# A change to a kernel

A Trainium2 kernel in raw Bass. Each change is traced through the code before it is run; then its result is given, and at the end why.

## The inputs

From the reference program:

~~~python
D_MODEL = 2048
BATCH = 1
SEQ = 256
DEPTH = 1
DEC_BATCH = 8
DEC_SEQ = 1
PAST_LEN = 2048
PAGE_SIZE = 128
S5_WIDTH = D_MODEL // 2
S5_GROUP = 16
S5_GROUPS = S5_WIDTH // S5_GROUP
S5_STATE = 64
HG_WIDTH = D_MODEL // 2
HG_HEAD_DIM = 128
HG_HEADS = HG_WIDTH // HG_HEAD_DIM
HG_CHUNK = 64
SPLIT_SIZES = (S5_WIDTH, HG_WIDTH, HG_WIDTH, HG_WIDTH, HG_WIDTH, D_MODEL, D_MODEL)
IN_COLS = sum(SPLIT_SIZES)
SPLIT_POINTS = tuple(np.cumsum(SPLIT_SIZES)[:-1].tolist())
N_GROUPS = 4
EXPERTS_PER_GROUP = 8
N_EXPERTS = N_GROUPS * EXPERTS_PER_GROUP
TOP_K = 2
D_EXPERT = 256
PLE_DIM = 256
DEEPNORM_ALPHA = (2 * DEPTH) ** 0.25
DEEPNORM_BETA = (8 * DEPTH) ** -0.25
LN_EPS = 1e-5
RMS_EPS = 1e-6
DT_MIN = 1e-3
DT_MAX = 1e-1
kernel_name = "s5_hgrn2_gated_parallel_hiermoe_decoder_step"
F32 = jnp.float32
~~~

The reference program's inputs, by name, type and shape:

~~~text
x_prompt: float32 [1, 256, 2048]
x_sample: float32 [8, 1, 2048]
p_prompt: float32 [1, 1, 256, 256]
p_sample: float32 [1, 8, 1, 256]
state_s5_re: float32 [1, 8, 64, 64]
state_s5_im: float32 [1, 8, 64, 64]
state_hgrn: float32 [1, 8, 8, 128, 128]
w_in: float32 [1, 2048, 9216]
s5_lambda_re: float32 [1, 64, 64]
s5_lambda_im: float32 [1, 64, 64]
s5_log_dt: float32 [1, 64]
s5_b_re: float32 [1, 64, 64, 16]
s5_b_im: float32 [1, 64, 64, 16]
s5_c_re: float32 [1, 64, 16, 64]
s5_c_im: float32 [1, 64, 16, 64]
s5_d: float32 [1, 1024]
s5_w_glu: float32 [1, 1024, 1024]
hg_lower_bounds: float32 [1, 1024]
hg_norm_gain: float32 [1, 128]
w_branch_a: float32 [1, 1024, 2048]
w_branch_b: float32 [1, 1024, 2048]
w_out: float32 [1, 2048, 2048]
ln1_gain: float32 [1, 2048]
ln1_bias: float32 [1, 2048]
w_group_router: float32 [1, 2048, 4]
b_group_router: float32 [1, 4]
w_expert_router: float32 [1, 2048, 32]
b_expert_router: float32 [1, 32]
w_exp_gate: float32 [1, 32, 2048, 256]
w_exp_up: float32 [1, 32, 2048, 256]
w_exp_down: float32 [1, 32, 256, 2048]
w_ple_proj: float32 [1, 256, 2048]
w_ple_gate: float32 [1, 2048, 2048]
ln2_gain: float32 [1, 2048]
ln2_bias: float32 [1, 2048]
~~~

## The kernel

This version passes the check below. Parts that the changes do not touch are left out, as marked.

~~~python
from contextlib import ExitStack
import numpy as np
import concourse.bass as bass
from concourse import mybir
F32 = mybir.dt.float32
F32R = mybir.dt.float32r
I32 = mybir.dt.int32
U32 = mybir.dt.uint32
ALU = mybir.AluOpType
ACT = mybir.ActivationFunctionType
AX_X = mybir.AxisListType.X
P = 128
D = 2048
# ... lines 14 to 24 left out
NEXP = GROUPS * EPG
# ... lines 26 to 28 left out
FIXED = 8
WIDE = 12
PAIRS = [[2 * g, 2 * g + 1] for g in range(NEXP // 2)]
QUADS = [[WIDE + 4 * g + i for i in range(4)] for g in range((NEXP - WIDE) // 4)]
PLANS = [[[0, 1, 2, 3], [4, 5, 6, 7]] + QUADS[:2] + PAIRS[4:6] + QUADS[2:]] + [PAIRS] * 4
BLOCKS = [[[0, 1], [2, 3], [4, 5], [6, 7], [8]]] + [[[2 * b, 2 * b + 1] for b in range(len(PAIRS) // 2)]] * 4
# ... lines 35 to 40 left out
TOK = [(0, 128), (128, 128), (256, 8)]
# ... lines 42 to 73 left out
def build(nc, t, outs):
# ... lines 75 to 78 left out
    R_Z = R_XT + KD * NT * 4
# ... lines 80 to 83 left out
    R_AR = R_HI + RH * 8192
    assert R_AR + 59776 <= end
    used_const = [R_CONST]
    def at(name, off, shape, dt=F32):
        return nc.alloc_sbuf_tensor_at(name, shape, dt, offset=off)
# ... lines 89 to 96 left out
    ident = const("ident", [P, 128])
# ... lines 98 to 104 left out
    masks_at = used_const[0]
# ... lines 106 to 126 left out
    U = at("U", R_Z, [P, KW, NT])
    Q = at("Q", R_Z + ZSZ, [P, KW, NT])
    FG = at("FG", R_Z + 2 * ZSZ, [P, KW, NT])
    IV = at("IV", R_Z + 3 * ZSZ, [P, KW, NT])
    G = at("G", R_Z + 4 * ZSZ, [P, KW, NT])
# ... lines 132 to 141 left out
    BBT = at("BBT", R_AR + 32768, [P, 2, KW, 128])
    CT = at("CT", R_AR + 40960, [P, 2, KW, 128])
# ... lines 144 to 201 left out
    atok = at("atok", R_Z, [P, 3, D])
# ... lines 203 to 209 left out
    outh = at("outh", R_AR + 16384, [P, 2, 512], F32R)
    outl = at("outl", R_AR + 20480, [P, 2, 512], F32R)
    Xg = at("Xg", R_Z + 24576, [P, KD, 256])
    mslot = [at(f"mslot{n}", off, [P, 2048]) for n, off in enumerate(
        [R_GAB + 8192 * q for q in range(4)] + [R_RAW + 8192 * q for q in range(4)] + [R_HI, R_HI + 8192] +
        [R_Z + 8192 * (q + 1) for q in range(EXTRA)])]
# ... lines 216 to 221 stand in the diff
    rowhi = at("rowhi", xs_at, [16, 256], F32R)
    rowlo = at("rowlo", xs_at + 1024, [16, 256], F32R)
    pick = at("pick", fin_at, [16, 16], F32R)
    ynorm = at("ynorm", R_GAB, [P, 3, D])
# ... lines 226 to 282 left out
    with ExitStack() as ctx:
        def sem(name):
            return ctx.enter_context(nc.semaphore(name))
        bank = [ctx.enter_context(nc.psum_tensor(f"bank{n}", [P, 512], F32)) for n in range(8)]
# ... lines 287 to 296 left out
        acc_read = [sem(f"bank{m}_read") for m in range(4)]
        sig_ready = sem("sigmoid_ready")
        misc_ready = sem("side_bank_ready")
        misc_read = {b: sem(f"side_bank{b}_read") for b in range(8)}
# ... lines 301 to 321 left out
        h_fin, h_done = sem("hg_final"), sem("hg_done")
        hpre, stat_done = sem("h_pre_ready"), sem("stats_taken")
        ln_var, ln_sq, ln_nmr = sem("variance"), sem("deviation"), sem("ln_scalars")
        gained = sem("gained")
# ... lines 326 to 331 stand in the diff
        r_exp, r_exp2 = sem("group_exp"), sem("expert_exp")
        gm_neg, e_diff = sem("group_max"), sem("expert_diff")
        comb_ready = sem("weights_ready")
        oh_ready, sel_ready, flag_ready = sem("groups_chosen"), sem("selection_ready"), sem("flag_ready")
# ... lines 336 to 342 left out
        out_high, out_low = sem("expert_out_high"), sem("expert_out_low")
# ... lines 344 to 363 left out
        for tau in range(NST):
            s5_at.setdefault(int(s5_time(tau) + 1e-6), []).append(tau)
        S5_END = int(s5_time(NST - 1)) + 1
        fin_at = {}
        for i in range(NST // 2):
            fin_at.setdefault(min(int(s5_time(2 * i + 1) + 1.5), S5_END), []).append(i)
        s5_pe = {}
        for i in range(NST // 2):
            events = [(s5_time(2 * i) - 0.5, "in", i)]
            if i < NST // 2 - 1:
                events.append((s5_time(2 * i + 2) + 0.25, "out", i))
            for when, what, pair in events:
                s5_pe.setdefault(int(4 * when + 1e-6), []).append((when, what, pair))
        hg_at = {}
        steps = [(at_, p) for p, at_ in enumerate([0, 1, 1.75, 2.5, 3.25, 4, 4.75, 5.25, 5.75, 6.25])]
        for hh in range(HG):
            steps += [(6.5 + 0.75 * hh, ("outer", hh)), (7.0 + 0.75 * hh, ("sample", hh)),
                      (7.5 + 0.75 * hh, ("turn", hh))]
        steps += [(10.0, "mean"), (10.5, "norm")]
        hg_quarter = {}
        for hg in range(2):
            for at_, p in sorted(steps, key=lambda x: x[0]):
                when = S5_END + 1 + (at_ + 11 * hg) * (N_GLU - S5_END - 1) / 22
                hg_at.setdefault(int(when), []).append((hg, p))
                hg_quarter[hg, p] = int(4 * when) % 4
        misc = {}
        uses = {b: 0 for b in range(8)}
        first_group = [sum(len(p) for p in PLANS[:rnd]) for rnd in range(len(PLANS))]
        first_block = [sum(len(b) for b in BLOCKS[:rnd]) for rnd in range(len(BLOCKS))]
        def block_of(rnd, g):
            for blk, groups in enumerate(BLOCKS[rnd]):
                if g in groups:
                    return blk, groups.index(g), g == groups[-1]
# ... lines 397 to 400 left out
        def ple_places(cb, kqs):
            for kq in kqs:
                m_at["pg", cb, kq] = len(m_size)
                m_size.append(16)
            if 3 in kqs:
                m_at["pp", cb] = len(m_size)
                m_size.append(16)
        def pieces(rnd, g):
            return ((0, 2), (2, 3), (3, 4)) if (rnd, g) == (0, len(PLANS[0]) - 1) else ((0, 2), (2, 4))
        def down_places(rnd, g):
            for h in range(len(pieces(rnd, g))):
                for i in range(len(PLANS[rnd][g])):
                    m_at["d", rnd, g, h, i] = len(m_size)
                    m_size.append(16)
        for rnd, plan in enumerate(PLANS):
            for g, experts in enumerate(plan):
                for s in range(4):
                    for i in range(len(experts)):
                        m_at["g", rnd, g, s, i] = len(m_size)
                        m_size.append(32)
# ... lines 421 to 427 left out
        def m_landed(eng, c):
            eng.wait_ge(m_land[lane(c)], sum(m_size[x] for x in range(c + 1) if lane(x) == lane(c)))
        def gate_up_done(eng, rnd, g):
            eng.wait_ge(m_used, m_at["g", rnd, g, 3, len(PLANS[rnd][g]) - 1] + 1)
# ... lines 432 to 437 stand in the diff
            return x.rearrange("p (k f) -> p k f", k=KD)
        def by_feature(x):
            return x.rearrange("p (k f) -> p f k", k=KD)
        def side_read(eng, name):
            n, b, use = misc[name]
            eng.wait_ge(misc_read[b], use)
        def summed(eng, blk, m):
            if m < 3:
                eng.wait_ge(acc_ready, 3 * blk + m + 1)
                return
            for b0, n0, kqs in ((BLK_O, N_O, 4), (BLK_BA, N_BA, 2), (BLK_BB, N_BB, 2),
                                (BLK_GLU, N_GLU, 2), (BLK_IN, N_IN, 4)):
                if blk >= b0:
                    eng.wait_ge(chunk_used, n0 + kqs * (blk - b0 + 1))
# ... lines 452 to 454 left out
        def _(pe):
            ring = [0, 1, 2, 3, 4, 5, 6, 7]
            def side(name):
                b = ring[0]
                ring.append(ring.pop(0))
                uses[b] += 1
                misc[name] = (len(misc), b, uses[b])
                if uses[b] > 1:
                    pe.wait_ge(misc_read[b], uses[b] - 1)
                return bank[b]
            def stored(name):
                side_read(pe, name)
            def mm(out, w, x, start, stop):
                return nc.tensor.matmul(out, w, x, start=start, stop=stop)
# ... lines 469 to 473 left out
            for k in range(KD):
# ... lines 475 to 477 left out
                for tt, (t0, tn) in enumerate(TOK):
                    last = nc.tensor.transpose(b[:, t0:t0 + tn], xtok[0:tn, tt, k * 128:(k + 1) * 128],
                                               ident[0:tn, 0:tn])
                last.then_inc(misc_ready, 1)
            ring[:] = [4, 5, 6, 7]
            for b in range(4):
                pe.wait_ge(misc_read[b], uses[b])
            def dense_chunk(n, blk, nk, kq, last_kq, xh, xl, xraw, slot, hslot, ahead=None):
                for m in range(4):
# ... lines 487 to 490 left out
                    for k in range(nk):
                        cols = slice(k * 512 + m * 128, k * 512 + (m + 1) * 128)
                        first, stop = kq == 0 and k == 0, last_kq and k == nk - 1
                        kx = kq * nk + k
                        if xh is None:
                            ins = mm(bank[m][:, 0:NT], raw[:, slot, cols], xraw[:, kx], first, stop)
                        else:
                            ins = mm3(bank[m][:, 0:NT], hi[:, hslot, cols], lo[:, slot, cols],
# ... lines 499 to 502 left out
            def s5_in(i):
                if i >= 1:
                    pe.wait_ge(bu_read, 2 * i)
                for ri in range(2):
                    for tau in (2 * i, 2 * i + 1):
                        k, j = divmod(tau, 4)
                        rows = slice(32 * j, 32 * j + 32)
                        last = mm(bank[4 + tau % 2][:, ri * T:(ri + 1) * T], BBT[rows, ri, k, :],
# ... lines 511 to 535 left out
            def hgrn(hg, p):
                H0 = hg * HG
                what, hh = p if isinstance(p, tuple) else (p, None)
                if p == 0:
                    if hg:
                        ring[:] = [6, 7]
                        for b in (4, 5):
                            pe.wait_ge(misc_read[b], uses[b])
# ... lines 544 to 556 left out
                if p in range(8):
# ... lines 558 to 561 left out
                    for hp in range(2):
# ... lines 563 to 565 left out
                        for q in range(4):
                            hh, c = 2 * hp + q // 2, q % 2
                            cs = slice(c * 128, (c + 1) * 128)
# ... lines 569 to 601 left out
                if what == "sample":
# ... lines 603 to 609 left out
                    for s in range(NB):
                        rows = slice(32 * (s % 4), 32 * (s % 4) + 32)
# ... lines 612 to 635 left out
            for c in range(N_GLU):
# ... lines 637 to 676 left out
                if c == 11:
                    ring[:] = [6, 7]
                    for b in (4, 5):
                        pe.wait_ge(misc_read[b], uses[b])
# ... lines 681 to 728 left out
            pe.wait_ge(misc_read[7], uses[7])
# ... lines 730 to 772 left out
            def fixed_counts():
                b = side("fixed")
                pe.wait_ge(oh_ready, 2)
                for tt, (t0, tn) in enumerate(TOK):
                    cs = slice(tt * FIXED, (tt + 1) * FIXED)
# ... lines 778 to 783 left out
            def counts():
                b = side("rank")
                pe.wait_ge(oh_ready, 3)
                for tt, (t0, tn) in enumerate(TOK):
                    cs = slice(tt * NEXP, (tt + 1) * NEXP)
# ... lines 789 to 794 left out
            downs = [0]
            ples = [0]
            def banks_free(m):
                if downs[0]:
                    pe.wait_ge(out_low, 4 * downs[0] - 3 + m)
# ... lines 800 to 817 left out
            def ple_projection(cb):
                c = m_at["pp", cb]
                m_landed(pe, c)
                for m in range(4):
                    pe.wait_ge(ple_sig, 4 * cb + m + 1)
                    for k in range(2):
                        last = mm(bank[m][:, 0:NT], mslot[lane(c)][:, k * 512 + m * 128:k * 512 + (m + 1) * 128],
# ... lines 825 to 829 left out
            def ple_tokens(cb):
                pe.wait_ge(ple_mul, 4 * cb + 4)
                for tt, (t0, tn) in enumerate(TOK):
                    b = side(("ple", cb, tt))
                    for q in range(4):
                        last = nc.tensor.transpose(b[0:tn, q * 128:(q + 1) * 128], plebuf[:, q, t0:t0 + tn],
                                                   ident[:, :])
                    last.then_inc(misc_ready, 1)
            stored("p0")
            stored("p1")
# ... lines 840 to 843 left out
            def rest(j):
                for tt, (t0, tn) in enumerate(TOK):
                    b = side(("rest", j, tt))
                    for q in range(4):
                        last = nc.tensor.transpose(b[0:tn, q * 128:(q + 1) * 128], HT[:, 4 * j + q, t0:t0 + tn],
                                                   ident[:, :])
                    last.then_inc(misc_ready, 1)
            def slots(rnd, g):
                ne = len(PLANS[rnd][g])
                blk, half, _ = block_of(rnd, g)
                cols, buf = slice(half * 128, (half + 1) * 128), blk % 2
                sel = [selm[:, buf, 0, cols].bitcast(F32), selm[:, buf, 1, cols].bitcast(F32),
                       sels[0:NB, buf, cols].bitcast(F32)]
                b = side(("st", rnd, g))
                for tt, (t0, tn) in enumerate(TOK):
                    last = nc.tensor.transpose(b[:, t0:t0 + tn], sel[tt], ident[0:tn, 0:tn])
# ... lines 860 to 862 left out
                for tt, (t0, tn) in enumerate(TOK):
                    e0 = PLANS[rnd][g][0]
# ... lines 865 to 881 left out
            def spread_scalars():
                pe.wait_ge(diag_ready, 1)
                for i in range(2):
                    b = side(("spread", i))
                    for tt, (t0, tn) in enumerate(TOK):
                        last = mm(b[:, t0:t0 + tn], ones[0:tn, :], diag[0:tn, i, t0:t0 + tn], True, True)
                    last.then_inc(misc_ready, 1)
            def scatter(rnd, g, nb):
                if nb == 0:
                    stored(("st", rnd, g))
                pe.wait_ge(out_low, 4 * (first_group[rnd] + g) + nb + 1)
                for tt, (t0, tn) in enumerate(TOK):
# ... lines 894 to 908 stand in the diff
                    mm(banks[tt][0:tn, :], SelT[:, g % 2, t0:t0 + tn], outl[:, nb % 2, :], False,
                       True).then_inc(misc_ready, 1)
            def gate_up(rnd, g, between):
                ne = len(PLANS[rnd][g])
                width = 128 // ne
                blk, place_in_block, _ = block_of(rnd, g)
                if place_in_block == 0 and (rnd, g) != (0, 0):
                    for u in range(5, 8):
                        stored(("ga", rnd, blk, u))
                if first_group[rnd] + g:
                    pe.wait_ge(hid_done, first_group[rnd] + g)
                else:
                    pe.wait_ge(misc_read[4], uses[4])
                for s in range(4):
                    slot = [m_at["g", rnd, g, s, i] for i in range(ne)]
                    if (rnd, g) == (0, 0):
                        for u in FIRST_GATHER[s]:
                            gather(0, 0, u)
                        stored(("ga", 0, 0, 2 * s))
                        stored(("ga", 0, 0, 2 * s + 1))
                    for i in range(ne):
                        m_landed(pe, slot[i])
                    for k in range(4):
                        kx = 4 * s + k
                        for i in range(ne):
                            rows = slice(width * i, width * (i + 1))
                            x = place_in_block * 128 + width * i
                            w = mslot[lane(slot[i])].rearrange("p (i k f) -> p k i f", k=4, i=2)
                            last = mm(bank[4][rows, :].rearrange("p (i f) -> p i f", i=2),
                                      Xg[:, kx, x:x + width], w[:, k], kx == 0, kx == 15)
# ... lines 939 to 952 stand in the diff
                    for nb in range(n0, n1):
                        banks_free(nb)
                        for j in range(2):
# ... lines 956 to 969 stand in the diff
                for j in range(2):
                    last = nc.tensor.transpose(b[:, j * 128:(j + 1) * 128], hid[:, j * 128:(j + 1) * 128],
                                               ident[:, :])
                last.then_inc(misc_ready, 1)
            def expert_round(rnd):
                groups = len(PLANS[rnd])
                if rnd == 0:
                    ring[:] = [5, 6, 7]
# ... lines 978 to 980 left out
                for g in range(groups):
                    nxt = next_block(rnd, g)
                    def between(s):
                        if g >= 2 and s < 2:
                            scatter(rnd, g - 2, 2 * s)
                            scatter(rnd, g - 2, 2 * s + 1)
# ... lines 987 to 997 left out
                        if (rnd, g, s) == (0, groups - 1, 3):
                            norm_rows(0)
                        if rnd == 0 and g in PLE_AT:
                            for kq in PLE_SLICE.get(s, ()):
                                ple_gate(PLE_AT[g], kq)
# ... lines 1003 to 1008 stand in the diff
                        ple_tokens(PLE_AT[g])
# ... lines 1010 to 1019 stand in the diff
                    b = side(("row", again, r))
                    for q in range(2):
                        one = pick[:, 2 * r + q:2 * r + q + 1].to_broadcast([16, 128])
                        mm(b[:, q * 256:(q + 1) * 256], one, rowhi[:, :], True, False)
                        last = mm(b[:, q * 256:(q + 1) * 256], one, rowlo[:, :], False, True)
# ... lines 1025 to 1028 left out
                pe.wait_ge(f_spread, again + 1)
                mm(b[:, 0:2], ssel[:, :], sscal[:, :], True, True).then_inc(misc_ready, 1)
            expert_round(0)
            spread_sample_scalars(0)
# ... lines 1033 to 1038 stand in the diff
                spread_sample_scalars(1)
        @block.sync
        def _(sp):
            cc = t["consts"]
# ... lines 1043 to 1058 left out
            sp.dma_start(ident[:, :], cc[:, C_ID:C_ID + 128]).then_inc(s_id, 16)
            for i, cs in enumerate((slice(0, D // 4), slice(D // 4, D // 2), slice(D // 2, D))):
                sp.dma_start(xtok[:, 0:2, cs], t["x_prompt"][0][:, cs].rearrange("(t p) d -> p t d", p=P)).then_inc(
                    s_x[i], 32)
                sp.dma_start(xtok[0:NB, 2, cs], t["x_sample"].rearrange("b a d -> (b a) d")[:, cs]).then_inc(
# ... lines 1064 to 1101 left out
            def expert_round(rnd):
                plan = PLANS[rnd]
# ... lines 1104 to 1107 left out
                def gate_up_load(g, s):
                    for i in range(len(plan[g])):
                        c = m_at["g", rnd, g, s, i]
                        slot_free(c)
                        for half, name in enumerate(("w_exp_gate", "w_exp_up")):
                            src = t[name][0, expert(g, i)].rearrange("o (p k) f -> p (o k) f", p=P)
                            dst = mslot[lane(c)][:, 1024 * half:1024 * (half + 1)]
                            sp.dma_start(dst.rearrange("p (k f) -> p k f", k=4),
                                         src[:, 4 * s:4 * s + 4, :]).then_inc(m_land[lane(c)], 16)
                def down_load(g):
                    for h, (n0, n1) in enumerate(pieces(rnd, g)):
                        for i in range(len(plan[g])):
# ... lines 1120 to 1122 left out
                            dst = mslot[lane(c)][:, 0:1024 * (n1 - n0)]
# ... lines 1124 to 1138 left out
            def store_rows(again):
                sp.wait_ge(f_turned, again + 1)
                sp.dma_start(srows[:, :], atok[0:NB, 2, :]).then_inc(f_small, 16)
                for tt, (t0, tn) in enumerate(TOK[0:2]):
                    dst = outs[0][0, t0:t0 + tn, :]
                    for half in range(2):
                        cs = slice(1024 * half, 1024 * (half + 1))
                        sp.wait_ge(f_out, 5 * again + 2 * tt + half + 1)
                        sp.dma_start(dst[:, cs], ynorm[0:tn, tt, cs]).then_inc(y_out, 16)
# ... lines 1148 to 1160 left out
        def _(pool):
# ... lines 1162 to 1195 left out
            for h in range(HEADS):
# ... lines 1197 to 1199 left out
                if h + 2 < HEADS:
                    pool.wait_ge(misc_ready, misc[("os", hg, hh)][0] + 1)
# ... lines 1202 to 1231 left out
            for tt in range(3):
                nc.gpsimd.memset(atok[:, tt, :], 0.0).then_inc(zeroed, 1)
# ... lines 1234 to 1236 left out
            pool.wait_ge(misc_ready, misc["ple", 3, 2][0] + 1)
# ... lines 1238 to 1243 left out
        def _(act):
            def side(name):
                n, b, use = misc[name]
                act.wait_ge(misc_ready, n + 1)
                return bank[b], misc_read[b]
            for k in range(KD):
                b, read = side(("x", k))
                nc.scalar.activation(XH[:, k, :], b[:, 0:NT], ACT.Copy).then_inc(xh_done, 1)
            act.wait_ge(landed[0], 16)
            for half in range(2):
                cs = slice(1024 * half, 1024 * (half + 1))
                nc.scalar.activation(hi[:, 0, cs], raw[:, 0, cs], ACT.Copy).then_inc((hi_first, hi_done)[half], 1)
            act.wait_ge(s_par, 48)
            nc.scalar.activation(dtn[:, :], dtn[:, :], ACT.Exp).then_inc(dt_exp, 1)
            def high(n):
# ... lines 1259 to 1263 left out
                nc.scalar.activation(hi[:, s % RH, :], raw[:, n % RD, :], ACT.Copy).then_inc(hi_done, 1)
            def hgrn(hg, p):
                what, hh = p if isinstance(p, tuple) else (p, None)
                if p == 0:
                    for c in range(2):
                        b, read = side(("v", hg, c))
                        nc.scalar.activation(vtok[:, c].rearrange("p h v -> p (h v)"), b[:, :],
                                             ACT.Copy).then_inc(read, 1)
                    act.wait_ge(h_zero, 2)
                    for name, dst, quads in (("sv", svq, (0, 64)), ("sk", skq, (0, 32))):
                        b, read = side((name, hg))
                        for r0 in quads:
                            nc.scalar.activation(dst[r0:r0 + NB, :], b[0:NB, :], ACT.Copy).then_inc(h_kvh, 1)
                if p == 8:
                    for c in range(2):
                        b, read = side(("k", hg, c))
                        nc.scalar.activation(ktok[:, c].rearrange("p h v -> p (h v)"), b[:, :],
                                             ACT.Copy).then_inc(read, 1)
                if p == 9:
                    b, read = side(("S", hg, 0))
                    nc.scalar.activation(S0[:, :, :].rearrange("p h v -> p (h v)"), b[:, :],
                                         ACT.Copy).then_inc(read, 1)
                if what == "sample":
# ... lines 1287 to 1290 left out
                    nc.scalar.activation(osam[:, hh % 2, :], b[:, 0:256], ACT.Copy).then_inc(read, 1)
# ... lines 1292 to 1299 left out
            def bulk(xh, xraw, ready):
                act.wait_ge(*ready)
                nc.scalar.activation(xh, xraw, ACT.Copy).then_inc(a_hi, 1)
            for c in range(N_GLU):
# ... lines 1304 to 1316 left out
                if c == 5 or c == 6:
                    for ri in range(2):
                        for half in range(2):
                            b, read = side((c, ri, half))
                            dst = (BBT, CT)[c - 5][:, ri, half * 4:half * 4 + 4, :].rearrange("p k n -> p (k n)")
                            nc.scalar.activation(dst, b[:, :], ACT.Copy,
                                                 scale=-1.0 if c == 6 and ri else 1.0).then_inc(read, 1)
                if c == 7:
                    b, read = side("s")
                    nc.scalar.activation(sT[:, :, :].rearrange("p r n -> p (r n)"), b[:, :], ACT.Copy).then_inc(
                        read, 1)
                for i in fin_at.get(c, []):
                    act.wait_ge(xt_ready, 2 * i + 2)
                    nc.scalar.activation(fin[:, :, 2 * i:2 * i + 2],
                                         xpair[i % 2][:, :, :, T - 1].rearrange("p t r -> p r t"),
                                         ACT.Copy).then_inc(fin_read, 1)
# ... lines 1333 to 1343 left out
                if c % 4 == 3:
                    for m in range(4):
# ... lines 1346 to 1353 left out
                        dst = (U, Q, FG, IV, G)[z][:, j] if z < 5 else (
                            GA[:, J - 5 * KW] if J < 5 * KW + KD else GB[:, J - 5 * KW - KD])
                        func = {0: ACT.Copy, 1: ACT.Silu, 3: ACT.Copy, 4: ACT.Silu}
                        nc.scalar.activation(dst, src, func[z] if z in func else ACT.Sigmoid).then_inc(
                            acc_read[m], 1)
            bulk(YBH[:, :, :], G[:, :, :], (h_done, 1))
            for n in range(N_GLU, N_END):
# ... lines 1361 to 1368 left out
                if n < N_BB and n % 2 == 1:
                    blk, b0 = (n - N_GLU) // 2, BLK_GLU
                    for m in range(4):
# ... lines 1372 to 1374 left out
                        nc.scalar.activation(sigtmp[:, k % 2, :], bank[m][:, 0:NT], ACT.Sigmoid).then_inc(
                            sig_ready, 1)
                if n == N_O:
                    for k in range(2):
                        b, read = side(f"p{k}")
                        nc.scalar.activation(pT[:, k, :], b[:, 0:NT], ACT.Copy).then_inc(read, 1)
                def to_htok(j):
                    for tt, (t0, tn) in enumerate(TOK):
                        b, read = side(("h", j, tt))
                        act.wait_ge(stat_done, 3 * j + tt + 1)
                        nc.scalar.activation(by_feature(htok[0:tn, tt, :])[:, 32 * j:32 * j + 32, :],
                                             b[0:tn, :].rearrange("p (f k) -> p f k", k=KD),
                                             ACT.Copy).then_inc(read, 1)
# ... lines 1388 to 1392 left out
                if n == N_END - 1:
                    to_htok(3)
                    act.wait_ge(logT_done, 1)
                    nc.scalar.activation(logT[:, :], bank[7][0:36, 0:NT], ACT.Copy).then_inc(logT_read, 1)
# ... lines 1397 to 1399 left out
                    for n, tt in enumerate(NORM_ORDER):
                        tn = TOK[tt][1]
# ... lines 1402 to 1404 left out
                        if n == 0:
                            act.wait_ge(norm_act, 1)
                            act.wait_ge(zeroed, 1)
                            nc.scalar.activation(hS[0:NB], by_k(htok[0:NB, 2, :]), ACT.Copy).then_inc(h_high, 1)
            for half in range(2):
                ks = slice(8 * half, 8 * half + 8)
                for tt in range(2):
                    act.wait_ge(norm_act, 2 + tt)
                    nc.scalar.activation(hH[:, tt, ks], by_k(htok[:, tt, :])[:, ks], ACT.Copy).then_inc(h_high, 1)
# ... lines 1414 to 1424 left out
            def ple_sigmoid(cb):
                if cb:
                    act.wait_ge(misc_ready, misc["ple", cb - 1, 2][0] + 1)
                for m in range(4):
# ... lines 1429 to 1432 left out
                    nc.scalar.activation(plebuf[:, m, :], bank[m][:, 0:NT], ACT.Sigmoid).then_inc(ple_sig, 1)
            def slots(rnd, g):
                b, read = side(("st", rnd, g))
                nc.scalar.activation(SelT[:, g % 2, :], b[:, 0:NT], ACT.Copy).then_inc(read, 1)
                b, read = side(("cg", rnd, g))
                ne = len(PLANS[rnd][g])
                width = 128 // ne
                for i in range(ne):
                    rows = slice(width * i, width * (i + 1))
                    last = nc.scalar.activation(combg[rows, g % 2:g % 2 + 1], b[rows, i:i + 1], ACT.Copy)
                last.then_inc(read, 1)
            def gather(rnd, blk, u):
                b, read = side(("ga", rnd, blk, u))
                n = 128 * len(BLOCKS[rnd][blk])
                for k in range(2 * u, 2 * u + 2):
                    cs = slice(k % 2 * 256, k % 2 * 256 + n)
                    last = nc.scalar.activation(Xg[:, k, 0:n], b[:, cs], ACT.Identity, bias=ln1[:, 1, k:k + 1],
                                                scale=ln1[:, 0, k:k + 1])
# ... lines 1451 to 1457 stand in the diff
                        act.wait_ge(misc_ready, misc[("sc", *group_before(rnd, g), nb + 2, 2)][0] + 1)
                    else:
                        act.wait_ge(sel_ready, 2)
                    nc.scalar.activation(outh[:, nb % 2, :], bank[nb][:, :], ACT.Copy).then_inc(out_high, 1)
            def copy_sums(g, nb):
                for tt, (t0, tn) in enumerate(TOK):
# ... lines 1464 to 1484 stand in the diff
                if rnd == 1:
                    act.wait_ge(f_out, 5)
                for u in range(8):
                    gather(rnd, 0, u)
                for g in range(groups):
                    nxt = next_block(rnd, g)
                    early = 6 if nxt is not None else 0
                    if (rnd, g) == (0, groups - 1):
                        act.wait_ge(ln2_ld, 32)
                        act.wait_ge(misc_ready, misc["ple", 3, 2][0] + 1)
                        nc.scalar.activation(pick[:, :], ident[0:16, 0:16], ACT.Copy)
                        nc.scalar.activation(rowhi[:, :], ln2row[:, :], ACT.Copy).then_inc(row_high, 1)
                    if g >= 2:
                        store(rnd, g - 2)
# ... lines 1499 to 1504 left out
                    if (rnd, g) == (0, groups - 1):
                        norm_rows(0)
                    for u in range(early, 8 if nxt is not None else early):
                        gather(rnd, nxt, u)
                    if rnd == 0 and g in PLE_AT:
# ... lines 1510 to 1519 stand in the diff
                    if r == 0:
                        gate_up_done(act, *((4, len(PLANS[4]) - 1) if again else (0, len(PLANS[0]) - 1)))
                    nc.scalar.activation(ln2[:, r // 4, (r % 4) * 512:(r % 4 + 1) * 512], b[:, :],
                                         ACT.Copy).then_inc(read, 1)
# ... lines 1524 to 1531 left out
            with act.If(more > 0):
                for rnd in range(1, len(PLANS)):
# ... lines 1534 to 1537 left out
        def _(dve):
# ... lines 1539 to 1546 left out
            def side(name):
                n, b, use = misc[name]
                dve.wait_ge(misc_ready, n + 1)
                return bank[b], misc_read[b]
# ... lines 1551 to 1560 left out
            for half in range(2):
                cs = slice(1024 * half, 1024 * (half + 1))
                dve.wait_ge((hi_first, hi_done)[half], 1)
                v.tensor_tensor(lo[:, 0, cs], raw[:, 0, cs], hi[:, 0, cs].bitcast(F32),
# ... lines 1565 to 1635 left out
            def output_matrix():
# ... lines 1637 to 1639 left out
                for ri in range(2):
                    dst = yblk[:, ri].rearrange("p t c -> p (t c)").rearrange("p (k g n) -> p k g n", g=2, n=64)
# ... lines 1642 to 1644 left out
            def last_powers(i, steps):
# ... lines 1646 to 1650 left out
                dst, x, y, op = ((Pr, cr, ci, ALU.subtract), (Pi, ci, cr, ALU.add))[i]
# ... lines 1652 to 1789 left out
            def scores(hg, i):
                for hp in range(2):
# ... lines 1792 to 1797 left out
                    v.copy_predicated(
                        Sc[:, 2 * hp:2 * hp + 2].rearrange("p h c t -> p (h c) t"),
                        masks[:, i, :].bitcast(U32).unsqueeze(1).to_broadcast([P, 4, 128]),
                        bank[4 + n % 2][:, :].rearrange("p (q t) -> p q t", q=4)).then_inc(h_scread, 1)
            def spread(hg, hh):
                if hh == 0:
                    side_read(dve, ("sv", hg))
                else:
                    dve.wait_ge(misc_ready, misc["ou", hg, hh - 1, 1][0] + 1)
# ... lines 1807 to 2115 left out
            def select(rnd, blk):
                plan = PLANS[rnd]
                groups = BLOCKS[rnd][blk]
                if blk >= 2:
                    dve.wait_ge(misc_ready, misc["cg", rnd, BLOCKS[rnd][blk - 2][-1]][0] + 1)
# ... lines 2121 to 2142 left out
            for n in range(N_GLU, N_END):
# ... lines 2144 to 2167 left out
                if N_BB <= n < N_BA and n % 2 == 1:
                    for m in range(4):
                        J = 4 * ((n - N_BB) // 2) + m
                        summed(dve, BLK_BB + J // 4, m)
                        v.tensor_tensor(GB[:, J, :], bank[m][:, 0:NT], GB[:, J, :], ALU.mult).then_inc(
                            acc_read[m], 1)
                if N_BA <= n < N_O and n % 2 == 1:
                    blk = (n - N_BA) // 2
                    for m in range(4):
                        J = 4 * blk + m
                        summed(dve, BLK_BA + blk, m)
                        v.tensor_tensor(GA[:, J, :], bank[m][:, 0:NT], GA[:, J, :], ALU.mult).then_inc(
# ... lines 2180 to 2186 left out
                if N_O <= n and (n - N_O) % 4 == 3:
                    for m in range(4):
                        J = n - N_O - 3 + m
                        summed(dve, BLK_O + J // 4, m)
                        v.scalar_tensor_tensor(out=XT[:, J, :], in0=XT[:, J, :], scalar=ALPHA,
                                               in1=bank[m][:, 0:NT], op0=ALU.mult, op1=ALU.add).then_inc(
# ... lines 2193 to 2271 left out
            def ple_product(cb):
                for m in range(4):
# ... lines 2274 to 2277 left out
                    v.tensor_tensor(plebuf[:, m, :], bank[m][:, 0:NT], plebuf[:, m, :], ALU.mult).then_inc(
                        ple_mul, 1)
            def ple_add(cb):
                for tt, (t0, tn) in enumerate(TOK):
                    b, read = side(("ple", cb, tt))
                    cs = slice(cb * 512, (cb + 1) * 512)
                    v.tensor_tensor(atok[0:tn, tt, cs], atok[0:tn, tt, cs], b[0:tn, :], ALU.add).then_inc(read, 1)
# ... lines 2285 to 2290 left out
            def rest(j):
                for tt, (t0, tn) in enumerate(TOK):
                    b, read = side(("rest", j, tt))
                    x = atok[0:tn, tt, j * 512:(j + 1) * 512]
# ... lines 2295 to 2299 left out
            def scatter(rnd, g, nb):
                for tt, (t0, tn) in enumerate(TOK):
                    b, read = side(("sc", rnd, g, nb, tt))
                    cs = slice(nb * 512, (nb + 1) * 512)
                    v.tensor_tensor(atok[0:tn, tt, cs], atok[0:tn, tt, cs], b[0:tn, :], ALU.add).then_inc(read, 1)
                if nb == 3:
                    for tt in range(3):
                        side_read(dve, ("sc", rnd, g, nb, tt))
            def store(rnd, g, nb):
                dve.wait_ge(out_high, 4 * (first_group[rnd] + g) + nb + 1)
                v.tensor_tensor(outl[:, nb % 2, :], bank[nb][:, :], outh[:, nb % 2, :].bitcast(F32),
                                ALU.subtract).then_inc(out_low, 1)
            def give_back(rnd, g, more=False):
                store(rnd, g, 0)
                store(rnd, g, 1)
                scatter(rnd, g, 0)
                store(rnd, g, 2)
                scatter(rnd, g, 1)
                if more:
                    rest(0)
                store(rnd, g, 3)
                scatter(rnd, g, 2)
                scatter(rnd, g, 3)
                if more:
                    for j in range(1, 4):
                        rest(j)
            def hidden(rnd, g):
                dve.wait_ge(silu_done, first_group[rnd] + g + 1)
                side_read(dve, ("cg", rnd, g))
                v.scalar_tensor_tensor(out=hid[:, :], in0=bank[4][:, FE:2 * FE], scalar=combg[:, g % 2:g % 2 + 1],
                                       in1=gsil[:, :], op0=ALU.mult, op1=ALU.mult).then_inc(hid_done, 1)
            def expert_round(rnd):
                groups = len(PLANS[rnd])
                if rnd:
                    for tt, (t0, tn) in enumerate(TOK):
                        for cs, taken in ((slice(0, FIXED), 64 if rnd > 1 else 32), (slice(FIXED, WIDE), 64),
                                          (slice(WIDE, NEXP), 64 if rnd > 1 else 32)):
                            link(v.tensor_scalar(rank[0:tn, tt, cs], rank[0:tn, tt, cs], -float(taken), None,
                                                 ALU.add))
                    settle()
                    dve.wait_ge(misc_ready, misc["cg", rnd - 1, len(PLANS[rnd - 1]) - 1][0] + 1)
                    select(rnd, 0)
                    select(rnd, 1)
                for g in range(groups):
                    if (rnd, g) == (0, 1):
                        dve.wait_ge(zeroed, 6)
                    if (rnd, g) == (0, groups - 1):
# ... lines 2347 to 2349 left out
                    if g >= 2:
                        give_back(rnd, g - 2, (rnd, g) == (0, REST_AT))
                    hidden(rnd, g)
                    if (rnd, g) == (0, 0):
                        features()
                    nxt = next_block(rnd, g)
                    if nxt is not None and nxt + 1 < len(BLOCKS[rnd]):
                        select(rnd, nxt + 1)
# ... lines 2358 to 2367 stand in the diff
            def final_link(ins):
                done[0] += 1
                ins.then_inc(tail, 1)
            def last_statistics(g, nb):
                for tt, (t0, tn) in enumerate(TOK):
                    side_read(dve, ("sc", 0, g, nb, tt))
                    final_link(v.bn_stats(stats[0:tn, tt, nb, :], atok[0:tn, tt, nb * 512:(nb + 1) * 512]))
            def row_statistics(nb):
                for tt, (t0, tn) in enumerate(TOK):
                    final_link(v.bn_stats(stats[0:tn, tt, nb, :], atok[0:tn, tt, nb * 512:(nb + 1) * 512]))
# ... lines 2378 to 2388 stand in the diff
                dve.wait_ge(tail, done[0])
                for tt, (t0, tn) in enumerate(TOK):
                    final_link(v.bn_aggr(mv[0:tn, tt, :], stats[0:tn, tt, :, :].rearrange("p a b -> p (a b)")))
                dve.wait_ge(tail, done[0])
                for tt, (t0, tn) in enumerate(TOK):
# ... lines 2394 to 2399 left out
                dve.wait_ge(tail, done[0])
# ... lines 2401 to 2404 left out
                for tt, (t0, tn) in enumerate(TOK[0:2]):
                    for step in range(2):
                        for half in range(2):
                            cs = slice(1024 * half, 1024 * (half + 1))
                            if step == 0:
                                v.scalar_tensor_tensor(out=ynorm[0:tn, tt, cs], in0=atok[0:tn, tt, cs],
                                                       scalar=mv[0:tn, tt, 0:1], in1=ln2[0:tn, 0, cs],
                                                       op0=ALU.subtract, op1=ALU.mult).then_inc(gained, 1)
                            else:
                                dve.wait_ge(gained, 5 * again + 2 * tt + half + 1)
                                v.scalar_tensor_tensor(out=ynorm[0:tn, tt, cs], in0=ynorm[0:tn, tt, cs],
                                                       scalar=rstd[0:tn, tt:tt + 1], in1=ln2[0:tn, 1, cs],
# ... lines 2417 to 2431 left out
            with dve.If(more > 0):
                for rnd in range(1, len(PLANS)):
# ... lines 2434 to 2436 left out
                dve.wait_ge(tail, done[0])
# ... lines 2438 to 2446 left out
def kernel(**inputs):
# ... lines 2448 to 2455 left out
    outs = [nc.dram_tensor(f"out_{i}", shape, F32, kind="ExternalOutput").ap() for i, shape in enumerate(_OUTS)]
# ... lines 2457 to 2459 left out
~~~

## The check

Each version is built for the chip and then run in the instruction-level simulator with its race detector on. The run must end, and the outputs must be finite and agree with the reference within bounds. A version can fail by a data race, a semaphore race, a deadlock, NaN or inf, wrong values, a read of memory that it has not written, or a refusal by the build. The simulator fills memory that was never written with NaN and refuses most reads of bytes that still belong to an earlier tile.

## Change 1, to the kernel above

~~~diff
--- before.py
+++ after.py
@@ -216,6 +216,7 @@
     gsil = at("gsil", masks_at, [P, FE])
     hid = at("hid", masks_at + 1024, [P, FE])
     hidT = at("hidT", masks_at + 2048, [P, 2, 128])
+    lastT = at("lastT", masks_at, [P, 2, 128])
     combg = at("combg", masks_at + 3072, [P, 2])
     ln2 = at("ln2", R_Z + 24576, [P, 2, D])
     ln2row = at("ln2row", finT_at, [16, 256])
@@ -326,6 +327,7 @@
         f_spread, f_turned, f_small = sem("sample_scalars_ready"), sem("sample_rows_spread"), sem("sample_rows_stored")
         f_vecs = sem("spread_gain_and_bias_loaded")
         norm_act = sem("normalized")
+        part_down = sem("first_block_of_piece_summed")
         w_gained, diag_ready = sem("router_weights_scaled"), sem("diagonals_ready")
         ht_mul, ht_done = sem("features_normalized"), sem("features_ready")
         logT_done, logT_read = sem("logits_summed"), sem("logits_copied")
@@ -432,6 +434,14 @@
         def down_done(eng, rnd, g, nb):
             h = [i for i, (n0, n1) in enumerate(pieces(rnd, g)) if n0 <= nb < n1][0]
             eng.wait_ge(m_used, m_at["d", rnd, g, h, len(PLANS[rnd][g]) - 1] + 1)
+        def early_part(rnd, g, nb):
+            return (rnd, nb) == (0, 0) and g >= len(PLANS[0]) - 2 or (rnd, g, nb) == (0, len(PLANS[0]) - 2, 2)
+        def late_down_done(eng, g, nb):
+            last = len(PLANS[0]) - 1
+            if early_part(0, g, nb):
+                eng.wait_ge(part_down, {(last - 1, 0): 1, (last - 1, 2): 2, (last, 0): 3}[g, nb])
+            else:
+                down_done(eng, 0, g, nb)
         def group_before(rnd, g):
             return (rnd, g - 1) if g else (rnd - 1, len(PLANS[rnd - 1]) - 1)
         def by_k(x):
@@ -894,15 +904,20 @@
                     b = side(("sc", rnd, g, nb, tt))
                     mm(b[0:tn, :], SelT[:, g % 2, t0:t0 + tn], outh[:, nb % 2, :], True, False)
                     mm(b[0:tn, :], SelT[:, g % 2, t0:t0 + tn], outl[:, nb % 2, :], False, True).then_inc(misc_ready, 1)
+            late = []
+            def last_sums(g):
+                cs = slice(3 * 512, 4 * 512)
+                pe.wait_ge(out_low, 4 * g + 2)
+                ring[:] = [0, 1] + ring
+                for tt, (t0, tn) in enumerate(TOK):
+                    late.append(side(("sc", 0, g, 3, tt)))
+                    stored(("sc", 0, g - 1, 3, tt))
+                    mm(late[tt][0:tn, :], ident[0:tn, 0:tn], atok[0:tn, tt, cs], True, False)
             def last_scatter(g, nb):
-                cs = slice(nb * 512, (nb + 1) * 512)
-                if nb == 0:
-                    stored(("st", 0, g))
-                banks = []
-                for tt, (t0, tn) in enumerate(TOK):
-                    banks.append(side(("sc", 0, g, nb, tt)))
-                    stored(("sc", 0, g - 1, nb, tt))
-                    mm(banks[tt][0:tn, :], ident[0:tn, 0:tn], atok[0:tn, tt, cs], True, False)
+                if nb < 3:
+                    scatter(0, g, nb)
+                    return
+                banks = late
                 pe.wait_ge(out_low, 4 * g + nb + 1)
                 for tt, (t0, tn) in enumerate(TOK):
                     mm(banks[tt][0:tn, :], SelT[:, g % 2, t0:t0 + tn], outh[:, nb % 2, :], False, False)
@@ -939,14 +954,16 @@
                             if k == 3:
                                 last.then_inc(m_used, 1)
                     between(s)
-            def down(rnd, g, after=None):
+            def down(rnd, g, after=None, hold=False):
                 ne = len(PLANS[rnd][g])
                 width = 128 // ne
                 stored(("hid", rnd, g))
                 for h, (n0, n1) in enumerate(pieces(rnd, g)):
                     if after is not None and h:
-                        for nb in range(*pieces(rnd, g)[h - 1]):
+                        for nb in ((0, 1), (0,), (1, 2))[h if hold else 0]:
                             after(nb)
+                        if hold and h == 2:
+                            last_sums(g)
                     slot = [m_at["d", rnd, g, h, i] for i in range(ne)]
                     for i in range(ne):
                         m_landed(pe, slot[i])
@@ -956,14 +973,16 @@
                             for i in range(ne):
                                 rows = slice(width * i, width * (i + 1))
                                 at_ = (j * (n1 - n0) + nb - n0) * 512
-                                last = mm(bank[nb][rows, :], hidT[:, j, rows],
+                                last = mm(bank[nb][rows, :], (lastT if hold else hidT)[:, j, rows],
                                           mslot[lane(slot[i])][:, at_:at_ + 512], j == 0, j == 1)
                                 if nb == n1 - 1 and j == 1:
                                     last.then_inc(m_used, 1)
+                        if early_part(rnd, g, nb):
+                            last.then_inc(part_down, 1)
+                downs[0] += 1
                 if after is not None:
-                    for nb in range(*pieces(rnd, g)[-1]):
+                    for nb in range(3 if hold else 2, 4):
                         after(nb)
-                downs[0] += 1
             def turn(rnd, g):
                 b = side(("hid", rnd, g))
                 pe.wait_ge(hid_done, first_group[rnd] + g + 1)
@@ -1003,6 +1022,12 @@
                             if s == 3:
                                 ple_projection(PLE_AT[g])
                     gate_up(rnd, g, between)
+                    if (rnd, g) == (0, groups - 1):
+                        turn(rnd, g)
+                        ring.append(4)
+                        down(rnd, g - 1, lambda nb: scatter(rnd, groups - 2, nb))
+                        down(rnd, g, lambda nb: last_scatter(groups - 1, nb), hold=True)
+                        return
                     if g:
                         down(rnd, g - 1)
                     if rnd == 0 and g in PLE_AT:
@@ -1010,10 +1035,7 @@
                     turn(rnd, g)
                 for nb in range(4):
                     scatter(rnd, groups - 2, nb)
-                if rnd:
-                    down(rnd, groups - 1, lambda nb: scatter(rnd, groups - 1, nb))
-                else:
-                    down(rnd, groups - 1, lambda nb: last_scatter(groups - 1, nb))
+                down(rnd, groups - 1, lambda nb: scatter(rnd, groups - 1, nb))
             def norm_rows(again):
                 pe.wait_ge(row_low, 1)
                 for r in range(8):
@@ -1033,6 +1055,9 @@
             pe.wait_ge(flag_ready, 1)
             more = pe.value_load(flag[0:1, 0:1], min_val=0, max_val=1)
             with pe.If(more > 0):
+                ring[:] = [5, 6, 7]
+                for b in (0, 1, 4):
+                    pe.wait_ge(misc_read[b], uses[b])
                 for rnd in range(1, len(PLANS)):
                     expert_round(rnd)
                 norm_rows(1)
@@ -1451,7 +1476,10 @@
                 last.then_inc(read, 1)
             def store(rnd, g):
                 for nb in range(4):
-                    down_done(act, rnd, g, nb)
+                    if rnd == 0:
+                        late_down_done(act, g, nb)
+                    else:
+                        down_done(act, rnd, g, nb)
                     if nb >= 2:
                         act.wait_ge(misc_ready, misc["sc", rnd, g, nb - 2, 2][0] + 1)
                     elif first_group[rnd] + g:
@@ -1464,21 +1492,13 @@
                     b, read = side(("sc", 0, g, nb, tt))
                     nc.scalar.activation(atok[0:tn, tt, nb * 512:(nb + 1) * 512], b[0:tn, :],
                                          ACT.Copy).then_inc(read, 1)
-            def last_store(g):
-                for nb in range(4):
-                    down_done(act, 0, g, nb)
-                    if nb < 2:
-                        act.wait_ge(misc_ready, misc["sc", 0, g - 1, nb + 2, 2][0] + 1)
-                    nc.scalar.activation(outh[:, nb % 2, :], bank[nb][:, :], ACT.Copy).then_inc(out_high, 1)
-                    if nb:
-                        for done in ((0, 1) if nb == 1 else (nb,)):
-                            copy_sums(g, done)
             def silu(rnd, g):
                 gate_up_done(act, rnd, g)
                 nc.scalar.activation(gsil[:, :], bank[4][:, 0:FE], ACT.Silu).then_inc(silu_done, 1)
             def turn(rnd, g):
                 b, read = side(("hid", rnd, g))
-                nc.scalar.activation(hidT[:, :, :].rearrange("p j s -> p (j s)"), b[:, 0:256], ACT.Copy).then_inc(
+                dst = lastT if (rnd, g) == (0, len(PLANS[0]) - 1) else hidT
+                nc.scalar.activation(dst[:, :, :].rearrange("p j s -> p (j s)"), b[:, 0:256], ACT.Copy).then_inc(
                     read, 1)
             def expert_round(rnd):
                 groups = len(PLANS[rnd])
@@ -1510,10 +1530,9 @@
                         ple_sigmoid(PLE_AT[g])
                     turn(rnd, g)
                 store(rnd, groups - 2)
-                if rnd:
-                    store(rnd, groups - 1)
-                else:
-                    last_store(groups - 1)
+                store(rnd, groups - 1)
+                if rnd == 0:
+                    copy_sums(groups - 1, 3)
             def norm_rows(again):
                 for r in range(8):
                     b, read = side(("row", again, r))
@@ -2358,10 +2377,18 @@
                     if rnd == 0 and g in PLE_AT:
                         ple_product(PLE_AT[g])
                         ple_add(PLE_AT[g])
-                give_back(rnd, groups - 2)
                 if rnd == 0:
+                    for nb in (0, 1):
+                        store(0, groups - 2, nb)
+                    for nb in (0, 1):
+                        scatter(0, groups - 2, nb)
+                    for nb in (2, 3):
+                        store(0, groups - 2, nb)
+                    for nb in (2, 3):
+                        scatter(0, groups - 2, nb)
                     last_give_back(groups - 1)
                 else:
+                    give_back(rnd, groups - 2)
                     give_back(rnd, groups - 1)
             tail = sem("final_chain")
             done = [0]
@@ -2378,11 +2405,14 @@
             def last_give_back(g):
                 store(0, g, 0)
                 store(0, g, 1)
+                scatter(0, g, 0)
                 last_statistics(g, 0)
+                store(0, g, 2)
+                scatter(0, g, 1)
+                scatter(0, g, 2)
                 last_statistics(g, 1)
-                store(0, g, 2)
+                store(0, g, 3)
                 last_statistics(g, 2)
-                store(0, g, 3)
                 last_statistics(g, 3)
                 v.memset(told, 0.0).then_inc(f_turned, 1)
             def final_norm(again):
~~~

### Trace

1. The hunks, in order.
 - `lastT` is a new SBUF view, [P,2,128] at `masks_at`.
 - `part_down` is a new semaphore.
 - `early_part` and `late_down_done` choose between `part_down` and `m_used`.
 - PE: `last_sums` opens three banks for column block 3. `last_scatter` uses plain `scatter` for nb < 3.
 - PE: `down` gains `hold`, a new interleave and `part_down` increments; `downs[0] += 1` moves ahead of the trailing `after` calls.
 - PE: the round-0 tail becomes turn(last), down(last-1), down(last), with bank 4 joining the ring. The ring is reset inside the `If`.
 - ACT: `store` uses `late_down_done`, `last_store` goes, `turn` picks `lastT`, and only `copy_sums(…, 3)` remains.
 - DVE: the order of the last two groups' stores and scatters changes, and blocks 0 to 2 are added by DVE.

2. Constants. `QUADS` has (32-12)/4 = 5 entries, so `PLANS[0]` has 2+2+2+3 = 9 groups and the last is 8, agreeing with `[8]` in `BLOCKS`. `first_group[0]` is 0. Group 8 has pieces (0,2),(2,3),(3,4); group 7 has (0,2),(2,4).

3. `lastT` bytes: 2*128*4 = 1024, exactly `gsil`'s span (`hid` starts at +1024, FE being 256). Is `gsil` still being read when ACT writes `lastT`? DVE's `hidden(0,8)` reads it and increments `hid_done`; PE's `turn` waits `hid_done` >= 9 before transposing, and ACT waits for that `misc_ready`. PE reads `lastT` after `stored(("hid", 0, 8))`. Round 1's `silu` overwrites it only after `gate_up_done(act, 1, 0)`, an `m_used` count that PE reaches after its group 8 matmuls; the Trainium skill's TensorE page has matmuls completing in program order. Meanwhile `hidT` still holds group 7, which is why the second buffer is needed.

4. Does turn(8) ahead of down(7) close a cycle? `hidden(8)` follows `give_back(0, 6)` on DVE, needing scatters of group 6. PE issues all four in `gate_up(8)` at s = 0 and 1, before turn(8). ACT runs `store(0, 6)` before turn(8) and does not need down(7) until `store(0, 7)`. Nothing printed needs down(7) earlier. The early `return` skips a PLE branch, but ACT waits for `misc["ple", 3, 2]` at the start of its group 8, so PLE work belongs to earlier groups.

5. Bank 4 enters through `ring.append(4)`. Its readers are `silu` and `hidden` of group 8; PE has already waited `hid_done` >= 9, after both reads. Let the ring after turn be [b,c,a,4], where a holds the turned hid. Group 7's scatters take bca, 4bc, a4b, ca4: twelve uses, returning to [b,c,a,4].

6. `part_down` values. PE increments after group 7 block 0 (1), group 7 block 2 (2), group 8 block 0 (3), matching the dictionary. Could one instruction carry both this and `m_used`? `m_used` goes on nb == n1-1, which is 1 and 3 for group 7 and 1, 2, 3 for group 8; the early blocks are 0 and 2 of group 7 and 0 of group 8, so none coincide. The increment is on the last matmul of j = 1. `m_used` keeps its gate(8), down(7), down(8) order.

7. Group 7 run by hand. PE writes banks 0 and 1 (`banks_free` asks out_low >= 25 and 26). ACT `store` copies block 0 at part_down 1 and block 1 through `m_used`; DVE runs store 0 and store 1, giving out_low 29 and 30. PE scatter 0 waits 29, scatter 1 waits 30 and reuses b, c after DVE's scatter 0, which needs nothing later. PE writes banks 2 and 3. ACT copies block 2 after sc(7,0), block 3 after sc(7,1). DVE stores 2 and 3, then PE's scatters 2 and 3 meet 31 and 32. DVE overwrites `outl` only after its own scatter waited for the reading matmul.

8. Group 8. `downs[0]` is 8, so banks 0 and 1 need out_low 29 and 30, already reached. ACT copies block 0 at part_down 3 after sc(7,2); block 1 after sc(7,3). DVE stores 0 and 1: out_low 33, 34. At h = 1 PE calls scatter 0 (wait 33; banks bca), then writes bank 2. ACT copies block 2 after `m_used` and sc(8,0). DVE runs scatter 0, statistics 0, store 2: out_low 35. At h = 2 PE runs scatter 1 (34; 4bc) and scatter 2 (35; a4b). Scatter 2 needs bank b back from scatter 1: DVE does scatter 1 directly after store 2, so no cycle.

9. `last_sums(8)`: the ring is [c,a,4,b], prefixed to [0,1,c,a,4,b], so banks 0, 1, c. Are banks 0 and 1 still holding unread block outputs? The wait `out_low` >= 34 follows DVE's read of both and, through `out_high`, ACT's. Bank c was used by sc(8,1), and `side` waits for its read. The atok block 3 operand waits `stored(("sc", 0, 7, 3, tt))`. Three different banks hold one open group each, and the next matmuls go to bank 3, so no `first_mm` clears another's bits.

10. `misc` numbers are taken in `last_sums` but incremented in `last_scatter(8,3)`. Between them only the bank 3 down runs, without a `side` call, so counter and numbering stay aligned. The final wait is out_low 36: DVE store 3 follows scatter 2 and statistics 1, whose inputs PE issued already; ACT's copy needs `m_used` of piece 2 and sc(8,1). It is reached.

11. Removed copies. `last_store`'s waits survive in `store`: sc(7,2) and sc(7,3) for blocks 0 and 1, sc(8,0) and sc(8,1) for 2 and 3. Blocks 0 to 2 of `atok` are now summed on DVE. Is the same-engine read of group 7's result fenced? `scatter(0,7,3)` ends with `side_read` for all tt, and DVE is strict FIFO, covering earlier adds. `last_statistics` likewise waits each `misc_read`. Block 3 is written by ACT after the identity matmuls read it, and statistics 3 waits for ACT's increments.

12. Later rounds. PE resets the ring to [5,6,7] and waits `misc_read` for banks 0, 1 and 4 at their full `uses` before the later rounds. With `hold` False, `down` calls blocks 0, 1, then 2, 3, as before; moving `downs` alters nothing that `scatter` reads.

13. Weighing: no fault found. The riskiest access is `last_sums` reusing banks 0 and 1, closed by `pe.wait_ge(out_low, 4 * g + 2)`; next is `lastT` over `gsil`, closed by the `hid_done` chain. Left-out lines around `silu` and `spread_sample_scalars` are a small residue. The forecast is that it passes.

Verdict before the run: it passes the check (chance of passing: 87 in 100).

### Result

The version passed the check. It also gave the right result on a Trainium2 chip.

## Why change 1 passed

A near version failed with a data race:

~~~text
RaceCondition: Single-core race (core 0)
READ(hidT_164) without proper synchronization with prior op WRITE(hidT_164) which is Activation instruction #514, but this READ is only synchronized with Activation instructions through #511.
Prior Instruction I-26533 : ACT Activation wait:S[side_bank_ready]>=307 out=[dt.float32@hidT_164_set:[[256, 128], [1, 256]]] in=[dt.float32@bank7_set:[[512, 128], [1, 256]], 0, 1, 0] func=ActivationFunctionType.Copy  update:S[side_bank7_read]++1
[cut]
~~~

From that version to this one:

~~~diff
--- before.py
+++ after.py
@@ -217,4 +217,5 @@
     hid = at("hid", masks_at + 1024, [P, FE])
     hidT = at("hidT", masks_at + 2048, [P, 2, 128])
+    lastT = at("lastT", masks_at, [P, 2, 128])
     combg = at("combg", masks_at + 3072, [P, 2])
     ln2 = at("ln2", R_Z + 24576, [P, 2, D])
@@ -973,5 +974,5 @@
                                 rows = slice(width * i, width * (i + 1))
                                 at_ = (j * (n1 - n0) + nb - n0) * 512
-                                last = mm(bank[nb][rows, :], hidT[:, j, rows],
+                                last = mm(bank[nb][rows, :], (lastT if hold else hidT)[:, j, rows],
                                           mslot[lane(slot[i])][:, at_:at_ + 512], j == 0, j == 1)
                                 if nb == n1 - 1 and j == 1:
@@ -1497,5 +1498,6 @@
             def turn(rnd, g):
                 b, read = side(("hid", rnd, g))
-                nc.scalar.activation(hidT[:, :, :].rearrange("p j s -> p (j s)"), b[:, 0:256], ACT.Copy).then_inc(
+                dst = lastT if (rnd, g) == (0, len(PLANS[0]) - 1) else hidT
+                nc.scalar.activation(dst[:, :, :].rearrange("p j s -> p (j s)"), b[:, 0:256], ACT.Copy).then_inc(
                     read, 1)
             def expert_round(rnd):
~~~

The easiest place to break is the new PE order in the last trip: `turn(rnd, g)` comes before `down(rnd, g - 1, …)`. After PE transposes `hid` of group 8, ACT may copy it at once, while PE has still to read group 7's transposed `hid` in `down`. That `down` waits with `stored(("hid", rnd, g))` for group 7's copy only, and nothing makes ACT's copy for group 8 wait for those matmuls.

The passing version needs no such wait, because `dst = lastT if (rnd, g) == (0, len(PLANS[0]) - 1) else hidT` gives group 8 other bytes, and `(lastT if hold else hidT)` reads them. `lastT` covers `gsil`; its reader finishes before PE's wait on `hid_done` lets the transpose run.

The near version wrote both groups to `hidT`. Its message names `hidT_164`: a read ordered only through Activation #511, against the write #514, a copy from `bank7` into 256 columns. That write is likely the `turn` of group 8, and the unnamed reader likely group 7's `down`. The kernel before the change ran `down(rnd, g - 1)` ahead of `turn(rnd, g)`, which protected it there.

The deciding rule, from the code and the message, is that ACT must not overwrite a buffer whose PE reads nothing orders. What the near version does on a chip is not run.

The trace in hindsight. Step 3 decided it: `hidT` still holds group 7, so the second buffer is needed, and `gsil`'s bytes are free after `hid_done` >= 9. The recount agrees: nine groups, 1024 bytes, `part_down` 1, 2 and 3, group 8's `out_low` 33 to 36, and banks 0, 1 and c for the held sums. The passes in simulator and on the chip settle the doubts of steps 4 and 8 to 10 about a cycle and about early reuse of banks, for the runs made. Step 4 inferred the early PLE groups from ACT's wait, as `PLE_AT` is left out. Step 13 left `silu` and `spread_sample_scalars` neighbours open for the same reason.

To carry over. When a change moves the producer of the next group's buffer ahead of the consumer of the previous group's, check that the two groups use different bytes or that the producer waits for the consumer. If the second buffer lies over an older one, check that the older one's last reader is ordered before the new write.
